# A change to a kernel

A Trainium2 kernel in raw Bass. Each change is traced through the code before it is run; then its result is given, and at the end why.

## The inputs

From the reference program:

~~~python
D_MODEL = 1024
BATCH = 1
SEQ = 512
DEPTH = 1
HEAD_DIM = 64
RWKV_HEADS = 8
RWKV_DIM = RWKV_HEADS * HEAD_DIM
LORA_W = 64
LORA_A = 64
LORA_G = 128
RWKV_COLS = 3 * RWKV_DIM + LORA_W + LORA_A + LORA_G
ATTN_PATTERNS = ((128, 1), (512, 4), (2048, 16))
ATTN_HEADS_PER_GROUP = 4
ATTN_HEADS = ATTN_HEADS_PER_GROUP * len(ATTN_PATTERNS)
ATTN_DIM = ATTN_HEADS * HEAD_DIM
ATTN_COLS = 3 * ATTN_DIM
ATTN_OUT_DIM = ATTN_HEADS_PER_GROUP * HEAD_DIM
ROT_DIM = HEAD_DIM // 4
ROPE_THETA = 500000.0
N_BRANCH = 2
IN_COLS = RWKV_COLS + ATTN_COLS + N_BRANCH * D_MODEL
MOE_GROUPS = 4
EXPERTS_PER_GROUP = 8
N_EXPERTS = MOE_GROUPS * EXPERTS_PER_GROUP
TOP_K_INNER = 2
D_EXPERT = D_MODEL // 2
MOE_BLOCK = 128
NORM_EPS = 1e-6
GN_EPS = 64e-5
DEPTH_2 = 2
CHUNK = 64
N_HEADS_A = 8
N_IDX_HEADS = 8
D_IDX = 64
TOPK_MAX = 256
Q_BLOCK = 128
N_HEADS_B = 8
N_PAST_CHUNKS = 8
BAND = (N_PAST_CHUNKS + 1) * CHUNK
REL_LO = -(CHUNK - 1)
REL_HI = 256
N_REL = REL_HI - REL_LO + 1
EPS = 1e-6
def setup_inputs(seed=0):
    out = dict(first_inputs(seed))
    for name, value in second_inputs(seed + 1).items():
        if name != "x":
            out[name + "_2"] = value
    return out
def setup_inputs(seed=0):
    import zlib
    import numpy as np
    out = dict(_drawn_inputs(seed))
    spreads = {}
    factors = {'gn_w': 2.832,
     'q_norm_g': 8.0,
     'k_norm_g': 8.0,
     'b_merge': 4.344,
     'b_router_group': 4.395,
     'b_router_expert': 3.527,
     'g_mix_2': 8.0,
     'b_in_2': 7.071,
     'qn_a_2': 8.0,
     'kn_a_2': 8.0,
     'qn_b_2': 8.0,
     'kn_b_2': 8.0,
     'rel_bias_2': 8.0,
     'g_ffn_2': 6.74}
    for name, (base, spread) in spreads.items():
        noise = np.random.default_rng([zlib.crc32(name.encode()), seed]).standard_normal(out[name].shape)
        drawn = base * np.exp(spread * noise) if base else spread * noise
        out[name] = jnp.asarray(drawn.astype(out[name].dtype))
    for name, factor in factors.items():
        out[name] = (out[name] * factor).astype(out[name].dtype)
    return out
~~~

## The kernel

This version passes the check below. Parts that the changes do not touch are left out, as marked.

~~~python
import itertools
from contextlib import ExitStack
import numpy as np
import concourse.bass as bass
from concourse import mybir
F32 = mybir.dt.float32
I32 = mybir.dt.int32
F32R = mybir.dt.float32r
BF16 = mybir.dt.bfloat16
ALU = mybir.AluOpType
# ... lines 11 to 17 stand in the diff
EPS = 1e-6
DECAY = float(np.exp(np.float64(-0.5)))
COLS = {}
_n = 0
# ... lines 22 to 37 left out
def constants():
# ... lines 39 to 60 left out
    half = np.arange(8, dtype=np.float32)
# ... lines 62 to 76 left out
    def up(self, name, *label, by=1):
        self.counts[name] = self.counts.get(name, 0) + by
        if label:
            self.also(name, *label)
        return self.handle(name), by
# ... lines 82 to 86 left out
    def at(self, *label):
        if not self.known:
            return None, 0
        name, value = self.known[label]
        return self.handle(name), value
    def now(self, name):
        return self.handle(name), self.counts.get(name, 0)
# ... lines 94 to 104 left out
class Engine:
    def __init__(self, e):
        self.e, self.seen = e, {}
    def wait_ge(self, sem, value):
        if value > 0 and self.seen.get(id(sem), 0) < value:
            self.seen[id(sem)] = value
            self.e.wait_ge(sem, value)
    def branch(self, flag):
        return self.e.If(self.e.value_load(flag, min_val=0, max_val=1024) > 0)
    def matmul(self, *a, **k):
        return self.e.matmul(*a, **k)
    def transpose(self, *a, **k):
        return self.e.transpose(*a, **k)
    def activation(self, *a, **k):
        return self.e.activation(*a, **k)
    def tensor_tensor(self, *a, **k):
        return self.e.tensor_tensor(*a, **k)
    def tensor_scalar(self, *a, **k):
        return self.e.tensor_scalar(*a, **k)
    def scalar_tensor_tensor(self, *a, **k):
        return self.e.scalar_tensor_tensor(*a, **k)
# ... lines 126 to 133 left out
    def reciprocal(self, *a, **k):
        return self.e.reciprocal(*a, **k)
# ... lines 136 to 160 left out
AT_CON, AT_COLB, AT_SMALL, AT_X, AT_H, AT_RING, AT_HALF, AT_FREE, TOP = (0, 1808, 2096, 2816, 6912, 15104, 19200, 25344,
                                                                       53200)
SIDE_BANKS = (4, 5, 6, 7)
GEMM_BANKS = (0, 1, 2, 3)
def program(nc, T, out):
    ctx = ExitStack()
    marks = Marks(nc, ctx)
    up, landed, also, at, now = marks.up, marks.landed, marks.also, marks.at, marks.now
    psum = ctx.enter_context(nc.psum_tensor("psum", [128, 8, 512], F32))
    def bank(i):
        return psum[:, i, :]
# ... lines 172 to 178 left out
    class Area:
        def __init__(self, lo, hi=TOP):
            self.lo, self.hi = lo, hi
        def __call__(self, name, *shape, dt=F32):
            self.lo += -self.lo % (16 if dt is F32R else 8)
            a = sb(name, self.lo, *shape, dt=dt)
            n = int(np.prod(shape))
            self.lo += n if dt is not BF16 else n // 2
            assert self.lo <= self.hi, (name, self.lo, self.hi)
            return a
    con = sb("con", AT_CON, NCONS)
    colb = sb("colb", AT_COLB, NCOLS)
# ... lines 191 to 196 stand in the diff
    t_pi = small("t_pi", 4, dt=I32)
    m_sum = small("m_sum", 48, 4)
    g8 = small("g8", 5)
    X = sb("X", AT_X, 4, 1024)
    hH, hL = sb("hH", AT_H, 8, 512, dt=F32R), sb("hL", AT_H + 4096, 8, 512, dt=F32R)
# ... lines 202 to 204 left out
    def K(name, lo=0, hi=None):
        o, w = CONS[name]
        return con[:, o + lo:o + (w if hi is None else hi)]
    def col(name, i, n=1):
        return colb[:, COLS[name][0] + i:COLS[name][0] + i + n]
    ident, ist = K("ident"), K("ist")
    tiles = []
# ... lines 212 to 232 left out
    LAST_WOVEN = len(tiles) - 1
# ... lines 234 to 240 left out
    G_proj, G_gate2, G_ffn = [], [], []
    for L in range(2):
# ... lines 243 to 254 left out
        part = []
# ... lines 256 to 260 left out
    LAST = len(tiles) - 1
# ... lines 262 to 294 left out
    spare = [rk(f"slot{i}", 512) for i in range(14)] + [sb(f"slot{14 + i}", AT_X + 512 * i, 512) for i in range(8)]
# ... lines 296 to 346 left out
    gg, aa = ([ex(f"{n}0", 512), sb(f"{n}1", EX_AT + 5120 + 512 * i, 512)] for i, n in enumerate(("gg", "aa")))
    aT = [sb(f"aT{u}", AT_HALF + 4096 + 512 * u, 4, 128) for u in range(2)]
    Gt = [sb(f"Gt{u}", EX_AT + 1024 * u, 1024) for u in range(2)]
    YH, YL = [sb(f"Y{n}", EX_AT + 2048 + 1024 * i, 1024, dt=F32R) for i, n in enumerate("HL")]
    SelT, row512 = sb("SelT", EX_AT + 7168, 512, dt=F32R), sb("row512", EX_AT + 7680, 8, 64)
    xnc = sb("xnc", EX_AT + 4096, 4, 1024)
    Sel32 = gg[0].rearrange("p (a b) -> p a b", a=4)
    LAST_PAIR = (0, 2, 4, 6, 1, 3, 5, 7)
# ... lines 355 to 361 stand in the diff
    rows = nc.dram_tensor("h_rows", [512, 1024], F32).ap()
    F_SLOTS, FULL_AT = (2, 3, 6), 7
    f_hT, f_xn, f_aF = sb("f_hT", W_AT[7], 8, 512), sb("f_xn", W_AT[0], 4, 1024), sb("f_aF", W_AT[1], 2, 4 * 512).rearrange("p u (a b) -> p u a b", a=4)
# ... lines 365 to 367 left out
    b2.lo = AT_FREE + 8192
    obH, obL, oaH, oaL = ([sb(f"{n}{j}", AT_FREE + 2048 * i + 512 * j, 512, dt=F32R) for j in range(4)]
                          for i, n in enumerate(("obH", "obL", "oaH", "oaL")))
    bias = sb("bias", AT_FREE + 5632, 4, 512)
# ... lines 372 to 380 left out
    n3_xn, n3_ht = sb("n3_xn", AT_FREE + 14336, 4, 1024), sb("n3_ht", AT_FREE + 18432, 2, 512)
# ... lines 382 to 388 left out
    gs = sb("gs", AT_FREE + 12288, 4, 512)
# ... lines 390 to 392 left out
    n4_xn, n4_ht = sb("n4_xn", AT_FREE, 4, 1024), sb("n4_ht", AT_FREE + 4096, 2, 512)
    TURN_BANKS, OUT_BANKS, GATE_BANKS = (4, 5), (6, 7), (2, 3)
    class Attention:
# ... lines 396 to 411 left out
        def last(self, u):
# ... lines 413 to 438 left out
    def attention1_order():
# ... lines 440 to 452 left out
        banks = {}
# ... lines 454 to 488 left out
    for L in range(2):
# ... lines 490 to 492 left out
    SLOT_PARTS = ((0, 2), (2, 16))
# ... lines 494 to 500 left out
        for n, (tag, ci, ch) in enumerate(WOVEN):
# ... lines 502 to 507 left out
        who, ci, ch = WOVEN[n]
# ... lines 509 to 522 left out
        after = {(0, 0): [("tables",)],
                 (0, 1): [("U", 0), ("shift", 12), ("shift", 13)],
                 (1, 0): [("x",)],
                 (1, 1): [("lora", 0, 0, 0)],
                 (1, 2): [("lora", 0, 0, 1), ("early", 0, 0, "cum")],
                 (1, 3): [("U", 1), ("lora", 0, 1, 0), ("shift", 4), ("kk", 0, "squares")],
# ... lines 529 to 537 left out
        for ci, ch in enumerate(G_rkv):
# ... lines 539 to 608 left out
    def head_steps(ci):
        norm = [("square", 0), ("square", 1), ("rsqrt",), ("scale", 0), ("scale", 1)]
# ... lines 611 to 623 left out
        for tb in range(1, 4):
# ... lines 625 to 629 left out
        for ci, ch in enumerate(G_proj[L]):
# ... lines 631 to 651 left out
        for c, ch in enumerate(G_gate2[L]):
# ... lines 653 to 664 left out
    def tensor_program(pe):
        free = {b: [] for b in range(8)}
        def clear(b):
            for label in free[b]:
                pe.wait_ge(*at(*label))
        def x_of(k):
            return hH[:, k, :], hL[:, k, :]
        def gemm(tag, ci, ch, banks, stay, pair, ready=None):
            for ti in range(len(ch.tiles)):
                yield from gemm_tile(tag, ci, ch, ti, banks, stay, pair, ready)
        def gemm_tile(tag, ci, ch, ti, banks, stay, pair, ready=None):
# ... lines 676 to 681 left out
        def gemm_bank(tag, ci, ch, ti, j, banks, stay, pair, ready=None):
# ... lines 683 to 690 left out
            for k in range(nk):
                if ready and j == 0:
                    pe.wait_ge(*at(*ready(k0 + k)))
# ... lines 694 to 708 left out
        def run(steps):
            for _ in steps:
                pass
        to_turn = []
        def norm(tag, xn):
            taken = "L" if tag == "n1" else "ht"
            for b in SIDE_BANKS:
                clear(b)
            for t in range(4):
                pe.wait_ge(*at(tag, "xn", t))
                for k in range(4):
                    i = pe.transpose(bank(SIDE_BANKS[k])[:, t * 128:(t + 1) * 128], xn[:, t, k * 128:(k + 1) * 128], ident)
# ... lines 721 to 731 stand in the diff
                i.then_inc(*up("norm_pe", tag, "turn", k))
                free[b] = [(tag, taken, k)]
                n -= 1
        def turn(tag, Z, j, b, ready, outs):
            clear(b)
            pe.wait_ge(*at(*ready))
            for t in range(4):
                i = pe.transpose(bank(b)[:, t * 128:(t + 1) * 128], Z[:, t, j * 128:(j + 1) * 128], ident)
            i.then_inc(*up("side_pe", tag, "turn", j))
# ... lines 741 to 957 left out
        def a1_score(u):
            kind, hp, b = UNITS1[u]
            banks = SCORE1[u % 2]
# ... lines 961 to 1016 left out
        def a1_spread(hp, what, b):
            clear(b)
            pe.wait_ge(*at("a1", "factors", hp))
            for r in range(4):
                for h in range(2):
                    i = pe.matmul(bank(b)[HP[h], r:512:4], {"FA": fA1, "FB": fB1}[what][:, hp, r, h:h + 1].to_broadcast([128, 64]),
                                  ident, start=True, stop=True)
# ... lines 1024 to 1033 left out
        def route():
# ... lines 1035 to 1037 left out
            for k in range(8):
# ... lines 1039 to 1041 left out
                half = slice(64 * (k % 2), 64 * (k % 2) + 36)
# ... lines 1043 to 1077 left out
        def slots(part):
            lo, hi = SLOT_PARTS[part]
# ... lines 1080 to 1207 left out
        def projection(L):
            tag, n_side = f"p{L}", 0
            ready = {"ki": "twice", "ka": "twice", "qi": "rope", "qa": "rope", "qb": "scale", "kb": "scale"}
            for step, *args in projection_order(L):
                if step == "tile":
                    ci, ti = args
                    run(gemm_tile(tag, ci, G_proj[L][ci], ti, GEMM_BANKS, "tokens", x_of, lambda k: (f"n3{L}", "L", k)))
                if step == "turn":
# ... lines 1216 to 1218 left out
                    Z = Zk if who in ("ki", "ka") else HEADS[who][0]
                    turn((tag, who), Z, j, b, (tag, who, ready[who]), [(tag, who, "o", j)])
                if step == "score":
# ... lines 1222 to 1229 left out
                    for h, b in enumerate(bs):
                        i = pe.matmul(bank(b)[:, 0:w], qiT[HP[h], hp, tb * 128:(tb + 1) * 128], kiT[HP[h], 0, 0:w],
                                      start=True, stop=True)
                        free[b] = [(tag, "relu", tb, 2 * hp + h)]
                    i.then_inc(*up("side_pe", tag, "score", tb, hp))
        def ffn(L):
# ... lines 1236 to 1245 stand in the diff
        handlers = {"rkv": rkv_tile, "kk": rw_kk, "lora": rw_lora, "values": rw_values, "prep": rw_prep, "bonus": rw_bonus,
                    "loop": rw_loop, "gated": rw_gated, "turned": rw_turned, "gemm": rw_gemm,
                    "turn": a1_turn, "mods": lambda: modulation(0)}
# ... lines 1249 to 1253 left out
        handlers |= {"score": a1_score, "turn1": a1_turn1, "out1": a1_out, "joint": a1_joint, "permute": a1_permute,
                     "spread": a1_spread}
# ... lines 1256 to 1276 left out
                experts_for_all()
        for x in LAST_PAIR:
            scatter(15, x)
# ... lines 1280 to 1286 stand in the diff
                    pe.wait_ge(*at(f"p{L}", who, "o", j))
            pe.wait_ge(*at(f"p{L}", "ka", "o", 0))
            gates = beside(L)
            for t in attention(A2[L]):
                for step, _, c, *x in gates.get(t, []):
                    if step == "gates":
                        gemm_bank(f"m2_{L}", ("g", c), G_gate2[L][c], *x, GATE_BANKS, "weights", x_of)
                if t == A2[L].lag:
                    pe.wait_ge(*at(f"p{L}", "va"))
# ... lines 1296 to 1302 stand in the diff
        def split_to(n, last=LAST_WOVEN):
            while done[0] <= min(n, last):
                m = done[0]
                ac.wait_ge(*at("tile_in", m))
                if half_before[m] is not None:
                    ac.wait_ge(*at("tile", half_before[m]))
                ac.activation(tile_view(halfH[half_of[m]], m), tile_view(ring[ring_of[m]], m),
                              COPY).then_inc(*up("split_act", "hsplit", m))
                done[0] += 1
        def ahead(ch, last=LAST_WOVEN):
            split_to(ch.tiles[-1][0] + 2, last)
        def by_lane(t):
            if t == 4:
                o, x = aa[0].rearrange("q (t p) -> q t p", t=4), xn2[:, :, 0:1024:8]
            else:
                ac.wait_ge(*at("n2", "xn", t))
                o = xnc[:, t, 128:1024].rearrange("q (k p) -> q k p", k=7)
                x = xn2[:, t, :].rearrange("q (p k) -> q k p", k=8)[:, 1:8, :]
            ac.activation(o, x, COPY).then_inc(*up("moe_act", "xnc", t))
        def norm(tag, xn, ht, scale, ready, first_tile, last):
            ac.wait_ge(*at("eps"))
            ac.activation(n_one, eps, SQRT).then_inc(*up("norm_act"))
            for t in range(4):
                ac.wait_ge(*at(*ready(t)))
                ac.activation(xn[:, t, :], X[:, t, :], SQUARE, scale=1.0 / 32,
                              accum_out=n_ss[:, t:t + 1]).then_inc(*up("norm_act", tag, "sq", t))
                if t >= 2:
                    lo, hi = (0, 3) if t == 2 else (3, 4)
                    ac.wait_ge(*now("norm_act"))
                    ac.activation(n_rs[:, lo:hi], n_ss[:, lo:hi], SQRT,
                                  bias=eps).then_inc(*up("norm_act", tag, "root", lo))
            ac.wait_ge(*at(tag, "rs", 0))
            ac.wait_ge(*now("norm_act"))
            ac.activation(xn[:, 2, :], X[:, 2, :], COPY, scale=n_rs[:, 2:3]).then_inc(*up("norm_act", tag, "xn", 2))
            if tag == "n2":
                for k in range(1, 8, 2):
                    ac.wait_ge(*at(tag, "turn", k))
                    ac.activation(hT[:, k, :], bank(SIDE_BANKS[k % 4]), COPY,
                                  scale=scale(k)).then_inc(*up("norm_act", tag, "ht", k))
                by_lane(0)
                ac.wait_ge(*at("lgT_zero"))
                ac.wait_ge(*at("logits"))
                ac.activation(lgT[64:100, :], bank(1)[64:100, :], COPY).then_inc(*up("moe_act", "lgT", 1))
                for t in range(1, 5):
                    by_lane(t)
                return
            split_to(first_tile, last)
            for k in range(8):
                if ht is None:
                    ac.wait_ge(*at(tag, "turn", k))
                    i = ac.activation(hH[:, k, :], bank(SIDE_BANKS[k % 4]), COPY, scale=scale(k))
                else:
# ... lines 1355 to 1360 stand in the diff
            for n, o in enumerate((sn, cs)):
                ac.wait_ge(*at(tag, "angle", n))
                ac.activation(o, o, ACT.Sin).then_inc(*up("hd_act", tag, "sin", n))
        def rw_kk(pr, x):
            if x == "root":
                ac.wait_ge(*at("kk_sum", pr))
                ac.activation(kk_n.rearrange("p t h -> p (t h)"), bank(Y_BANK)[:, 0:8], SQRT).then_inc(*up("rw_act", "kk_sqrt", pr))
        def rw_lora(pr, d, n):
            name = ("lw", "a")[n]
            ac.wait_ge(*at("pe", pr, d, name))
            ac.activation(SL[d][name], bank(ADA_BANK), SIG,
                          bias=col(("wd0", "ag0")[n], 4 * d + pr)).then_inc(*up(f"rw_act{d}", "ev", pr, d, name))
        def rw_values(pr):
# ... lines 1374 to 1378 left out
            ac.activation(Vn[pr % 2], bank(ADA_BANK), COPY).then_inc(*up("rw_act", "Vn", pr))
        def rw_early(pr, d, x):
            A, s = f"rw_act{d}", SL[d]
            if x == "cum":
                ac.wait_ge(*at("ev", pr, d, "cum"))
                ac.activation(s["e1"], s["cum"], EXP, scale=-DECAY).then_inc(*up(A, "ev", pr, d, "e1"))
                ac.activation(s["e3"], s["cum"], EXP, scale=DECAY).then_inc(*up(A, "ev", pr, d, "e3"))
            if x == "cl":
                ac.wait_ge(*at("ev", pr, d, "cl"))
                ac.activation(s["lw"], s["lw"], EXP, scale=-DECAY).then_inc(*up(A, "ev", pr, d, "elw"))
        def rw_prep(pr, d, i):
            if 5 <= i < 8:
# ... lines 1391 to 1393 left out
                ac.activation(piece(d, name), bank(CHAIN_BANKS[d][i % 2]),
                              COPY).then_inc(*up(f"rw_act{d}", "ev", pr, d, name))
            elif i >= 14 and PRODS[i - 14][0] in BY_ACT:
                name = PRODS[i - 14][0]
                ac.wait_ge(*at("pe", pr, d, name))
                ac.activation(piece(d, name), bank(CHAIN_BANKS[d][i % 2]),
                              COPY).then_inc(*up(f"rw_act{d}", "ev", pr, d, name))
        def rw_norming(pr, i):
            if i == 4:
                ac.wait_ge(*at("var_ms", pr))
                ac.activation(var, var, SQRT).then_inc(*up("rw_act", "var_root", pr))
        def rw_turned(pr):
            ac.wait_ge(*at("y_turned", pr))
            ac.activation(yH[pr], bank(CHAIN_BANKS[1][1]), COPY).then_inc(*up("rw_act", "yH", pr))
# ... lines 1408 to 1411 left out
        def rw_spill(n, j):
            tag, ci, ch = WOVEN[n]
            ac.wait_ge(*at(tag, ci, j))
            if tag in "qk":
# ... lines 1416 to 1420 left out
                ac.activation(Zst[:, j, 0:ch.w], b, COPY).then_inc(*up("ev_act", "a1", tag, ci, "z", j))
                ac.activation(b, b, SQUARE).then_inc(*up("ev_act", "a1", tag, ci, "sq", j))
                return
            o = staged(ch.w)
            ac.activation(o, bank(GEMM_BANKS[j])[:, 0:ch.w], COPY).then_inc(*up("ev_act", tag, ci, "out", j))
# ... lines 1426 to 1460 left out
        def root(tag, who, ss):
# ... lines 1462 to 1472 left out
        def attention(A):
            for t in range(A.n + A.lag + 5):
                yield t
                if t < A.n and A.last(t):
# ... lines 1477 to 1480 left out
                    for h in range(2):
                        S = A.S[:, n % A.n_s, h, 0:A.width[n]]
                        ac.activation(S, S, EXP, bias=A.nm[:, n % A.n_s, h:h + 1],
                                      accum_out=A.l[:, n % 8, h:h + 1]).then_inc(*up("at_act", A.tag, "e", n, h))
# ... lines 1485 to 1508 left out
        def merge(tag, biases, last):
            plan, wo = merges[tag]
            g, mF = mbuf[tag[0:2]]
            for n, (half, second, br, prod) in enumerate(plan):
# ... lines 1513 to 1515 left out
                for cb in range(4):
                    ac.activation(g[n][:, cb, :], g[n][:, cb, :], SIG,
                                  bias=biases(8 * br + half * 4 + cb)).then_inc(*up("ev_act", tag, "gate", n, cb))
# ... lines 1519 to 1525 left out
        def experts():
# ... lines 1527 to 1530 left out
            for j in range(16):
# ... lines 1532 to 1541 left out
                for n in range(2):
# ... lines 1543 to 1545 left out
                    ac.activation(YH[:, n * 512:(n + 1) * 512], bank(2 + n), COPY,
                                  scale=gslot[:, j:j + 1]).then_inc(*up("moe_act", "YH", j, n))
# ... lines 1548 to 1553 left out
        def experts_for_all():
            ac.wait_ge(*at("flag"))
            known = dict(ac.seen)
            with ac.branch(flag[0:1, 0:1]):
                for m in range(128):
# ... lines 1559 to 1562 left out
                    ac.activation(gg[m % 2], bank(b), SIG).then_inc(*up("f_act", "f_sig", m))
# ... lines 1564 to 1598 left out
        def gate_kept(L, c, j):
# ... lines 1600 to 1603 left out
            ac.activation(stage2[m % 2], bank(GATE_BANKS[j]), COPY).then_inc(*up("ev_act", tag, ("g", c), "out", j))
# ... lines 1605 to 1607 left out
        def ffn(L):
            tag = f"f{L}"
            for part, (ups, nk, down) in enumerate(G_ffn[L]):
                for n, (c0, w, (gate, upw)) in enumerate(ups):
                    nb, d0 = w // 128, sum(x[1] for x in ups[:n]) // 128
                    ahead(gate, LAST)
                    for cb in range(nb):
                        ac.wait_ge(*at(tag, ("g", part, n), cb))
                        if n:
# ... lines 1617 to 1623 stand in the diff
                        ac.wait_ge(*at(tag, "a", part, d0 + cb))
                        if part:
                            ac.wait_ge(*at(tag, ("d", 0, 1), 3))
                        ac.activation(aH[:, d0 + cb, :], gs[:, cb, :],
                                      COPY).then_inc(*up("ev_act", tag, "aH", part, d0 + cb))
                for ch in down:
                    ahead(ch, LAST)
        for t in (1, 3):
            ac.dma_start(X[:, t, :], T["x"][0, t * 128:(t + 1) * 128, :]).then_inc(*landed(f"x{t}", "x_in", t))
        norm("n1", n1_xn, None, lambda k: col("norm1", k), lambda t: ("x_in", t), 0, LAST_WOVEN)
        ac.wait_ge(*at("consts"))
        ac.activation(cact, col("c", 0, 8), SIG).then_inc(*up("ev_act", "c_sig"))
        def rkv_tile(ci, ti):
            split_to(G_rkv[ci].tiles[ti][0] + 2)
        def rkv_out(ci):
            for cb in range(G_rkv[ci].w // 128):
                j = G_rkv[ci].c0 // 128 + cb
                ac.wait_ge(*at("rkv", ci, cb))
                ac.activation(U[:, j, 1:513], bank(GEMM_BANKS[cb]), COPY).then_inc(*up("ev_act", "U", j))
                also("ev_act", "rkv", ci, "out", cb)
        def x_ready():
            ac.wait_ge(*at("us", 13))
            ac.activation(US[0:64, 12, :], US[0:64, 12, :], ACT.Tanh).then_inc(*up("rw_act"))
            ac.activation(US[:, 13, :], US[:, 13, :], SIG).then_inc(*up("rw_act", "x_ready"))
# ... lines 1648 to 1655 left out
        def a1_exp(u):
            ac.wait_ge(*at("a1", "nm", u))
            for h in range(2):
                ac.activation(S1[:, u % NS1, h, :], S1[:, u % NS1, h, :], EXP, bias=nm1[:, u, h:h + 1],
                              accum_out=l1[:, u, h:h + 1]).then_inc(*up("at_act", "a1", "e", u, h))
        def a1_turn1(u, b):
# ... lines 1662 to 1664 left out
            ac.activation(PT1[:, u % NP1, :, :].rearrange("p h x -> p (h x)"), bank(b),
                          COPY).then_inc(*up("at_act", "a1", "pt", u))
        def a1_joint_out(hp, b):
            ac.wait_ge(*at("a1", "joint", hp))
            ac.activation(J1[hp], bank(b), COPY).then_inc(*up("at_act", "a1", "J", hp))
        def a1_factors(hp):
            ac.wait_ge(*at("a1", "less", hp))
            ac.activation(fA1[:, hp, :, :], fA1[:, hp, :, :], EXP).then_inc(*up("at_act", "a1", "shrink", hp))
        def a1_spread_out(hp, what, b):
            if what == "FB":
                ac.wait_ge(*at("a1", "spread", "FB", hp))
                ac.activation(FB1[hp], bank(b), COPY).then_inc(*up("at_act", "a1", "FB", hp))
        def a1_keep(hp):
            ac.wait_ge(*at("a1", "o", 4 * hp + 3))
            ac.activation(OA1[hp], bank(OUT_BANKS[hp]), COPY).then_inc(*up("at_act", "a1", "OA", hp))
        def a1_finish(hp):
            ac.wait_ge(*at("a1", "oF", hp))
            ac.activation(oH[hp], oF1, COPY).then_inc(*up("at_act", "a1", "oH", ("g", hp)))
# ... lines 1683 to 1685 left out
        for step, *args in attention1_order():
            if step in handlers:
                handlers[step](*args)
            if (step, *args) == ("step", N1 + 2):
                split_to(LAST_WOVEN + 1, FIRST_OF_SECOND - 1)
        merge("m1", lambda n: col("bm", n), FIRST_OF_SECOND - 1)
# ... lines 1692 to 1707 stand in the diff
        def split_to(n, last=LAST_WOVEN):
            while done[0] <= min(n, last):
                m = done[0]
                ve.wait_ge(*at("hsplit", m))
                ve.tensor_tensor(tile_view(halfL[half_of[m]], m), tile_view(ring[ring_of[m]], m),
                                 tile_view(halfH[half_of[m]], m).bitcast(F32), SU).then_inc(*up("split_dve", "lsplit", m))
                done[0] += 1
                if beside_ffn[0]:
                    next(beside_ffn[0], None)
        def ahead(ch, last=LAST_WOVEN):
            split_to(ch.tiles[-1][0] + 2, last)
        def norm(tag, xn, ht, scale, shift, first_tile, last):
            D = "norm_dve"
            for lo, hi, ts in ((0, 3, (0, 1)), (3, 4, (3,))):
                ve.wait_ge(*at(tag, "root", lo))
                ve.reciprocal(n_rs[:, lo:hi], n_rs[:, lo:hi]).then_inc(*up(D, tag, "rs", lo))
                ve.wait_ge(*now(D))
                for t in ts:
                    ve.tensor_scalar(xn[:, t, :], X[:, t, :], n_rs[:, t:t + 1], None, M).then_inc(*up(D, tag, "xn", t))
            if tag == "n2":
                for k in range(0, 8, 2):
                    ve.wait_ge(*at(tag, "turn", k))
                    ve.tensor_scalar(hT[:, k, :], bank(SIDE_BANKS[k % 4]), scale(k), None,
                                     M).then_inc(*up(D, tag, "ht", k))
                return
            split_to(first_tile, last)
            for what, k in (("ht", 0), ("ht", 1), ("L", 0), ("ht", 2), ("L", 1), ("ht", 3), ("L", 2), ("L", 3), ("ht", 4),
                            ("ht", 5), ("L", 4), ("ht", 6), ("L", 5), ("ht", 7), ("L", 6), ("L", 7)):
                if what == "ht" and shift is not None:
                    ve.wait_ge(*at(tag, "turn", k))
                    if k > 1:
                        ve.wait_ge(*at(tag, "L", k - 2))
                    ve.tensor_scalar(ht[:, k % 2, :], bank(SIDE_BANKS[k % 4]), scale(k), shift(k), M,
                                     AD).then_inc(*up(D, tag, "ht", k))
                if what == "L":
                    ve.wait_ge(*at(tag, "H", k))
                    if shift is None:
                        i = ve.scalar_tensor_tensor(out=hL[:, k, :], in0=bank(SIDE_BANKS[k % 4]), scalar=scale(k),
                                                    in1=hH[:, k, :].bitcast(F32), op0=M, op1=SU)
# ... lines 1747 to 1752 stand in the diff
            D = "hd_dve"
            ve.wait_ge(*at(tag, "pos_in"))
            ve.tensor_copy(t_pf, t_pi).then_inc(*up(D))
# ... lines 1756 to 1760 left out
            for n, o in enumerate((sn, cs)):
# ... lines 1762 to 1764 left out
                ve.tensor_scalar(t_k, t_k, 12582912.0, None, SU).then_inc(*up(D))
# ... lines 1766 to 1931 left out
                    ve.tensor_scalar(Sn, bn, end, None, M).then_inc(*up(D, "S", pr, d, s))
# ... lines 1933 to 1975 left out
        def a1_sum(who, ci, t):
            Z, H = a1_z(ci)
# ... lines 1978 to 1980 left out
        def a1_ms(who, ci):
            Z, H = a1_z(ci)
            ve.wait_ge(*now(H_))
            ve.tensor_scalar(z_ss[:, :, 0:H], z_ss[:, :, 0:H], 1.0 / 64, EPS, M, AD).then_inc(*up(H_, "a1", who, ci, "ms"))
        def a1_scale(who, ci, t):
            Z, H = a1_z(ci)
# ... lines 1987 to 1992 left out
        def a1_gain(who, ci):
            ve.wait_ge(*at("gqk_in"))
            Z, H = a1_z(ci)
            gained(Z, H, z_g[who])
        def a1_rope_(who, ci, half):
            for n in range(2):
                ve.wait_ge(*at("t1", "sin", n))
            Z, H = a1_z(ci)
# ... lines 2001 to 2029 left out
        def rope(tag, who, Z, H, tmp, half=None):
            nt, ts = (4, slice(0, 4)) if half is None else (2, slice(2 * half, 2 * half + 2))
# ... lines 2032 to 2054 left out
        def attention(A):
            D = "at_dve"
            for t in range(A.n + A.lag + 5):
                if t < A.n:
# ... lines 2059 to 2072 left out
                    for h in range(2):
                        ve.tensor_tensor_reduce(out=A.S[:, s, h, lo:hi], in0=bank(A.score_banks[t % 2][h])[:, 0:hi - lo],
                                                in1=job["pieces"][i][2][h], scale=1.0,
                                                scalar=A.mx[:, s, i - 1, h:h + 1] if i else SENT, op0=AD, op1=MX,
                                                accum_out=A.mx[:, s, i, h:h + 1]).then_inc(*up(D, A.tag, "fill", t, h))
# ... lines 2078 to 2144 left out
        def first(o, n, w, mx, ix):
            ve.wait_ge(*now(O_))
            ve.tensor_tensor(n, o, repeat_rows(ix, 4), M).then_inc(*up(O_))
            ve.wait_ge(*now(O_))
            ve.tensor_reduce(mx, n, AX, MX).then_inc(*up(O_))
            ve.wait_ge(*now(O_))
            ve.tensor_tensor(n, n, repeat_cols(mx, w), ALU.is_equal).then_inc(*up(O_))
            ve.wait_ge(*now(O_))
            ve.tensor_tensor(o, o, n, M).then_inc(*up(O_))
        def route():
            ve.tensor_scalar(ix4, K("iota", 0, 4), -1.0, 4.0, M, AD).then_inc(*up(O_))
            ve.tensor_copy(sums16[:, 0, :], K("before")).then_inc(*up(O_))
# ... lines 2157 to 2202 left out
        def selected(part):
            lo, hi = (2 * x for x in SLOT_PARTS[part])
# ... lines 2205 to 2208 left out
        def slot_tokens(part):
            lo, hi = SLOT_PARTS[part]
# ... lines 2211 to 2267 left out
        def added(j, x):
# ... lines 2269 to 2273 left out
            ve.tensor_tensor(xs, xs, bank(rows_bank(j, x)), AD).then_inc(*up(O_, "added", j, x))
# ... lines 2275 to 2349 left out
        def modulated(L):
            D = "side_dve"
            if L:
                ve.wait_ge(*at("f0", "x", 1, 1, 3))
                ve.wait_ge(*at("mod_out", 0))
                ve.wait_ge(*at("mods", 1))
            ve.wait_ge(*now(D))
            ve.tensor_tensor(mod, bank(GEMM_BANKS[0])[:, 0:48] if L else mods, col(f"bada{L}", 0, 48), AD).then_inc(*up(D, "mod", L))
            ve.wait_ge(*now(D))
            for o, lo, g in ((scm, 8, "gmix"), (scf, 32, "gffn")):
                ve.tensor_scalar(o, mod[:, lo:lo + 8], 1.0, None, AD).then_inc(*up(D))
                ve.wait_ge(*now(D))
                ve.tensor_tensor(o, o, col(f"{g}{L}", 0, 8), M).then_inc(*up(D))
            ve.wait_ge(*now(D))
        def projection(L):
            tag, n_side, n_r, D = f"p{L}", 0, 0, H_
            for step, *args in projection_order(L):
                who = args[0] if args else None
                Z, H, _ = HEADS.get(who, (None, None, None))
# ... lines 2369 to 2400 left out
                if step == "twice":
                    ve.wait_ge(*now(D))
                    if who == "ka":
                        ve.wait_ge(*at((tag, "ki"), "turn", 0))
# ... lines 2405 to 2446 left out
        def ffn(L):
            tag, D = f"f{L}", "ev_dve"
            beside_ffn[0] = None if L else modulation(1)
            for part, (ups, nk, down) in enumerate(G_ffn[L]):
                for n, (c0, w, (gate, upw)) in enumerate(ups):
                    nb, d0 = w // 128, sum(x[1] for x in ups[:n]) // 128
# ... lines 2453 to 2465 stand in the diff
                        ve.wait_ge(*at(tag, "aH", part, d0 + cb))
                        ve.tensor_tensor(aL[:, d0 + cb, :], gs[:, cb, :], aH[:, d0 + cb, :].bitcast(F32),
                                         SU).then_inc(*up(D, tag, "aL", part, d0 + cb))
# ... lines 2469 to 2475 stand in the diff
                                      tag, ("d", part, n), "out", tb)
                        i.then_inc(*up(D, tag, "x", part, n, tb))
        ve.wait_ge(*at("consts"))
        ve.memset(eps, EPS).then_inc(*up("norm_dve", "eps"))
# ... lines 2480 to 2484 left out
        norm("n1", n1_xn, None, lambda k: col("norm1", k), None, 0, LAST_WOVEN)
# ... lines 2486 to 2501 left out
        def a1_fill(u):
# ... lines 2503 to 2508 left out
            for h in range(2):
                ve.tensor_tensor_reduce(out=S1[:, u % NS1, h, :], in0=bank(SCORE1[u % 2][h])[:, 0:256],
                                        in1=toe[:, MASK1[b]:MASK1[b] + 256] if kind == "near" else toe[:, 384:640],
                                        scale=1.0, scalar=SENT if kind == "near" else was1[:, hp, b, 2 * h:2 * h + 1], op0=AD,
                                        op1=MX, accum_out=mx1[:, u, h:h + 1]).then_inc(*up(D1, "a1", "fill", u, h))
# ... lines 2514 to 2519 left out
        def a1_factors(hp):
# ... lines 2521 to 2523 left out
            ve.tensor_tensor(A, was1[:, hp, :, 0:4:2], mx1[:, u0:u0 + 4, :], SU).then_inc(*up(D1, "a1", "less", hp))
# ... lines 2525 to 2530 left out
            ve.reciprocal(B, B).then_inc(*up(D1))
            ve.wait_ge(*now(D1))
            ve.tensor_tensor(A, A, B, M).then_inc(*up(D1, "a1", "factors", hp))
        def a1_spread_out(hp, what, b):
            if what == "FA":
                ve.wait_ge(*at("a1", "spread", "FA", hp))
                ve.wait_ge(*at("a1", "OA", hp))
                ve.tensor_tensor(OA1[hp], OA1[hp], bank(b), M).then_inc(*up(D1, "a1", "FA", hp))
        def a1_finish(hp):
            ve.wait_ge(*at("a1", "o", 8 + 4 * hp + 3))
            ve.wait_ge(*at("a1", "FB", hp))
            ve.tensor_tensor(FB1[hp], FB1[hp], bank(OUT_BANKS[hp]), M).then_inc(*up(D1, "a1", "added", hp))
# ... lines 2543 to 2545 left out
            ve.tensor_tensor(oL[hp], oF1, oH[hp].bitcast(F32), SU).then_inc(*up(D1, "a1", "oL", ("g", hp)))
# ... lines 2547 to 2549 left out
        for step, *args in attention1_order():
            if step in handlers:
                handlers[step](*args)
            if (step, *args) == ("step", N1 + 2):
                split_to(LAST_WOVEN + 1, FIRST_OF_SECOND - 1)
        merge("m1", FIRST_OF_SECOND - 1)
        norm("n2", xn2, None, lambda k: col("norm2", k), None, None, None)
# ... lines 2557 to 2566 stand in the diff
            projection(L)
            gates = beside(L)
            for t in attention(A2[L]):
                for step, _, c, *x in gates.get(t, []):
                    if step == "gates" and x[1] == 0:
                        split_to(G_gate2[L][c].tiles[x[0]][0] + 2, LAST)
                if t < 16:
                    top(L, t)
# ... lines 2575 to 2582 stand in the diff
        po.dma_start(colb, T["cols"]).then_inc(*landed("consts", "consts"))
        po.dma_start(lora[0:64, :, :], T["w_decay_up"][0].rearrange("d k n -> k d n")).then_inc(*landed("lora"))
        po.dma_start(lora[64:128, :, :], T["a_gate_up"][0].rearrange("d k n -> k d n")).then_inc(*landed("lora"))
        po.dma_start(gup, T["g_up"][0]).then_inc(*landed("lora"))
        for h in range(2):
            for buf, src in ((gnw, "gnw"), (gnb, "gnb")):
                row = T[src][h:h + 1, :].to_broadcast([64, 256]).rearrange("p (a b) -> p a b", a=4)
# ... lines 2590 to 2593 left out
        for who, src in (("q", "q_norm_g"), ("k", "k_norm_g")):
            po.dma_start(z_g[who], T[src][:, 0:16].to_broadcast([128, 16])).then_inc(*landed("gqk"))
# ... lines 2596 to 2620 left out
        po.dma_start(X, T["x"][0].rearrange("(t p) d -> p t d", p=128)).then_inc(*landed("x_again", "x_again"))
# ... lines 2622 to 2642 left out
        for L in range(2):
            tag = f"p{L}"
            po.wait_ge(*at(f"n3{L}", "L", 7))
            for n, name in enumerate(("qn_a_2", "kn_a_2")):
                po.dma_start(gn[:, n, :], T[name][L:L + 1, 0:16].to_broadcast([128, 16])).then_inc(*landed("gn"))
# ... lines 2648 to 2765 left out
        for tb in range(4):
# ... lines 2767 to 2802 left out
    for L in range(2):
# ... lines 2804 to 2836 left out
~~~

## The check

Each version is built for the chip and then run in the instruction-level simulator with its race detector on. The run must end, and the outputs must be finite and agree with the reference within bounds. A version can fail by a data race, a semaphore race, a deadlock, NaN or inf, wrong values, a read of memory that it has not written, or a refusal by the build. The simulator fills memory that was never written with NaN and refuses most reads of bytes that still belong to an earlier tile.

## Change 1, to the kernel above

~~~diff
--- before.py
+++ after.py
@@ -11,7 +11,7 @@
 ACT = mybir.ActivationFunctionType
 AX = mybir.AxisListType.X
 M, AD, SU, MX = ALU.mult, ALU.add, ALU.subtract, ALU.max
-COPY, EXP, SIG, SQRT, SQUARE = ACT.Copy, ACT.Exp, ACT.Sigmoid, ACT.Sqrt, ACT.Square
+COPY, EXP, SIG, SQRT, SQUARE, IDENT = ACT.Copy, ACT.Exp, ACT.Sigmoid, ACT.Sqrt, ACT.Square, ACT.Identity
 NEG = -1e30
 SENT = -3e38
 SLOTS = 64
@@ -191,6 +191,7 @@
     small = Area(AT_SMALL, AT_X)
     cact, mods, flag = small("cact", 8), small("mods", 48), small("flag", 1, dt=I32)
     n_ss, n_rs, eps, n_one = small("n_ss", 4), small("n_rs", 4), small("eps", 1), small("n_one", 1)
+    n_s0 = small("n_s0", 4)
     mod, scm, scf = small("mod", 48), small("scm", 8), small("scf", 8)
     cs, sn, t_pf, t_ang, t_k = (small("cs", 4, 8), small("sn", 4, 8), small("t_pf", 4), small("t_ang", 4, 8),
                                 small("t_k", 4, 8))
@@ -355,7 +356,7 @@
     def rows_bank(j, x):
         if j < 15 and x == 7:
             return 0
-        return 6 + (x // 2 if j == 15 else x) % 2
+        return x // 2 % 2 if j == 15 else 6 + x % 2
     def turn_bank(j):
         return 7 if j else 6
     n2 = col("norm2p", 0, 8)
@@ -721,11 +722,30 @@
                     if t == 3:
                         i.then_inc(*up("norm_pe", tag, "turn", k))
                         free[SIDE_BANKS[k]] = [(tag, taken, k)]
-            to_turn.extend((tag, taken, xn, k) for k in range(4, 8))
+            to_turn.extend((tag, taken, xn, k, SIDE_BANKS) for k in range(4, 8))
+        def raw_norm(tag, banks, spare, first):
+            for b in banks:
+                clear(b)
+            for t in range(4):
+                pe.wait_ge(*at(*first(t)))
+                for k in range(4):
+                    i = pe.transpose(bank(banks[k])[:, t * 128:(t + 1) * 128], X[:, t, k * 128:(k + 1) * 128], ident)
+                    if t == 3:
+                        i.then_inc(*up("norm_pe", tag, "turn", k))
+                        free[banks[k]] = [(tag, "ht", k)]
+            clear(spare)
+            for t in range(4):
+                pe.wait_ge(*at(tag, "rs", t // 3 * 3))
+                i = pe.matmul(bank(spare)[:, t * 128:(t + 1) * 128], n_rs[:, t:t + 1].to_broadcast([128, 128]), ident,
+                              start=True, stop=True)
+                if t >= 2:
+                    i.then_inc(*up("norm_pe", tag, "spread", t - 2))
+            free[spare] = [(tag, "RS", 1)]
+            to_turn.extend((tag, "ht", X, k, banks) for k in range(4, 8))
         def turn_up_to(last, n=4):
             while to_turn and n and to_turn[0][3] <= last:
-                tag, taken, xn, k = to_turn.pop(0)
-                b = SIDE_BANKS[k - 4]
+                tag, taken, xn, k, banks = to_turn.pop(0)
+                b = banks[k - 4]
                 clear(b)
                 for t in range(4):
                     i = pe.transpose(bank(b)[:, t * 128:(t + 1) * 128], xn[:, t, k * 128:(k + 1) * 128], ident)
@@ -1236,10 +1256,10 @@
             tag = f"f{L}"
             for part, (ups, nk, down) in enumerate(G_ffn[L]):
                 for n, (c0, w, (gate, upw)) in enumerate(ups):
-                    run(gemm(tag, ("g", part, n), gate, GEMM_BANKS, "weights", x_of, lambda k: (f"n4{L}", "L", k)))
-                    run(gemm(tag, ("u", part, n), upw, SIDE_BANKS, "weights", x_of))
+                    run(gemm(tag, ("g", part, n), gate, SIDE_BANKS, "weights", x_of, lambda k: (f"n4{L}", "L", k)))
+                    run(gemm(tag, ("u", part, n), upw, GEMM_BANKS, "weights", x_of))
                 for n, ch in enumerate(down):
-                    run(gemm(tag, ("d", part, n), ch, (GEMM_BANKS, SIDE_BANKS)[n], "tokens",
+                    run(gemm(tag, ("d", part, n), ch, (SIDE_BANKS, GEMM_BANKS)[n], "tokens",
                              lambda k: (aH[:, k, :], aL[:, k, :]), lambda k, part=part: (tag, "aL", part, k)))
         pe.wait_ge(*at("consts"))
         norm("n1", n1_xn)
@@ -1280,7 +1300,7 @@
         for L in range(2):
             if L:
                 modulation(1)
-            norm(f"n3{L}", n3_xn)
+            raw_norm(f"n3{L}", SIDE_BANKS, GEMM_BANKS[3], lambda t, L=L: ("f0", "x", 1, 0, t) if L else ("added", 15, 2 * t))
             projection(L)
             for who in ("qa", "qb", "kb"):
                 for j in range(4):
@@ -1296,7 +1316,7 @@
                     pe.wait_ge(*at(f"p{L}", 5, "out", 3))
             merge(f"m2_{L}", lambda k: (oaH[k], oaL[k]), lambda k: (obH[k], obL[k]),
                   lambda k: (f"a2{L}", "oL", ("a", k)), lambda k: (f"a2{L}", "oL", ("b", k)))
-            norm(f"n4{L}", n4_xn)
+            raw_norm(f"n4{L}", GEMM_BANKS, SIDE_BANKS[3], lambda t, L=L: (f"m2_{L}", "x", 0, t))
             ffn(L)
     def scalar_program(ac):
         done = [0]
@@ -1355,6 +1375,28 @@
                     ac.wait_ge(*at(tag, "ht", k))
                     i = ac.activation(hH[:, k, :], ht[:, k % 2, :], COPY)
                 i.then_inc(*up("norm_act", tag, "H", k))
+                if k == 3:
+                    split_to(first_tile + 2, last)
+        def raw_norm(tag, xn, ht, shift, spare, first, second, first_tile, last):
+            ac.wait_ge(*at("eps"))
+            ac.activation(n_one, eps, SQRT).then_inc(*up("norm_act"))
+            for half, ready, o in ((0, first, n_s0), (1, second, n_ss)):
+                for t in range(4):
+                    ac.wait_ge(*at(*ready(t)))
+                    cs_ = slice(512 * half, 512 * half + 512)
+                    ac.activation(xn[:, t, cs_], X[:, t, cs_], SQUARE, scale=1.0 / 32,
+                                  accum_out=o[:, t:t + 1]).then_inc(*up("norm_act", tag, "sq", half, t))
+            ac.wait_ge(*at(tag, "sum", 0))
+            ac.activation(n_rs[:, 0:3], n_ss[:, 0:3], SQRT).then_inc(*up("norm_act", tag, "root", 0))
+            ac.wait_ge(*at(tag, "sq", 1, 3))
+            ac.activation(n_rs[:, 3:4], n_ss[:, 3:4], SQRT, bias=n_s0[:, 3:4]).then_inc(*up("norm_act", tag, "root", 3))
+            for n, ts in enumerate((slice(0, 384), slice(384, 512))):
+                ac.wait_ge(*at(tag, "spread", n))
+                ac.activation(xn[:, 0, ts], bank(spare)[:, ts], COPY).then_inc(*up("norm_act", tag, "RS", n))
+            split_to(first_tile, last)
+            for k in range(8):
+                ac.wait_ge(*at(tag, "ht", k))
+                ac.activation(hH[:, k, :], ht[:, k % 2, :], IDENT, bias=shift(k)).then_inc(*up("norm_act", tag, "H", k))
                 if k == 3:
                     split_to(first_tile + 2, last)
         def rope_tables(tag):
@@ -1617,7 +1659,7 @@
                             ac.wait_ge(*at(tag, "aL", part, d0 - 4 + cb))
                         elif part:
                             ac.wait_ge(*at(tag, "aL", 0, 8 + cb))
-                        ac.activation(gs[:, cb, :], bank(GEMM_BANKS[cb]),
+                        ac.activation(gs[:, cb, :], bank(SIDE_BANKS[cb]),
                                       SIG).then_inc(*up("ev_act", tag, "sig", part, n, cb))
                     ahead(upw, LAST)
                     for cb in range(nb):
@@ -1692,16 +1734,18 @@
         norm("n2", xn2, None, lambda k: col("norm2", k), lambda t: ("m1", ("w", 1), "out", t), None, None)
         experts()
         for L in range(2):
-            norm(f"n3{L}", n3_xn, n3_ht, None, lambda t, L=L: ("f0", "x", 1, 1, t) if L else ("added", 15, 2 * t + 1),
-                 G_proj[L][0].tiles[0][0], LAST)
+            raw_norm(f"n3{L}", n3_xn, n3_ht, lambda k: mod[:, k:k + 1], GEMM_BANKS[3],
+                     lambda t, L=L: ("f0", "x", 1, 0, t) if L else ("added", 15, 2 * t),
+                     lambda t, L=L: ("f0", "x", 1, 1, t) if L else ("added", 15, 2 * t + 1), G_proj[L][0].tiles[0][0], LAST)
             projection(L)
             gates = beside(L)
             for t in attention(A2[L]):
                 for step, *x in gates.get(t, []):
                     (gate_tile if step == "gates" else gate_kept)(*x)
             merge(f"m2_{L}", lambda n, L=L: col(f"bg{L}", n), LAST)
-            norm(f"n4{L}", n4_xn, n4_ht, None, lambda t, L=L: (f"m2_{L}", "x", 1, t), G_ffn[L][0][0][0][2][0].tiles[0][0],
-                 LAST)
+            raw_norm(f"n4{L}", n4_xn, n4_ht, lambda k: mod[:, 24 + k:25 + k], SIDE_BANKS[3],
+                     lambda t, L=L: (f"m2_{L}", "x", 0, t), lambda t, L=L: (f"m2_{L}", "x", 1, t),
+                     G_ffn[L][0][0][0][2][0].tiles[0][0], LAST)
             ffn(L)
     def vector_program(ve):
         done, beside_ffn = [0], [None]
@@ -1747,6 +1791,34 @@
                     else:
                         i = ve.tensor_tensor(hL[:, k, :], ht[:, k % 2, :], hH[:, k, :].bitcast(F32), SU)
                     i.then_inc(*up(D, tag, "L", k))
+                if (what, k) == ("L", 3):
+                    split_to(first_tile + 2, last)
+        def raw_norm(tag, xn, ht, scale, shift, banks, first_tile, last, between=None):
+            D = "norm_dve"
+            ve.wait_ge(*at(tag, "sq", 0, 3))
+            ve.tensor_scalar(n_s0, n_s0, EPS, None, AD).then_inc(*up(D))
+            ve.wait_ge(*now(D))
+            ve.wait_ge(*at(tag, "sq", 1, 2))
+            ve.tensor_tensor(n_ss[:, 0:3], n_ss[:, 0:3], n_s0[:, 0:3], AD).then_inc(*up(D, tag, "sum", 0))
+            for lo, hi in ((0, 3), (3, 4)):
+                ve.wait_ge(*at(tag, "root", lo))
+                ve.reciprocal(n_rs[:, lo:hi], n_rs[:, lo:hi]).then_inc(*up(D, tag, "rs", lo))
+            if between is not None:
+                between()
+            split_to(first_tile, last)
+            ve.wait_ge(*at(tag, "RS", 1))
+            for what, k in (("ht", 0), ("ht", 1), ("L", 0), ("ht", 2), ("L", 1), ("ht", 3), ("L", 2), ("L", 3), ("ht", 4),
+                            ("ht", 5), ("L", 4), ("ht", 6), ("L", 5), ("ht", 7), ("L", 6), ("L", 7)):
+                if what == "ht":
+                    ve.wait_ge(*at(tag, "turn", k))
+                    if k > 1:
+                        ve.wait_ge(*at(tag, "L", k - 2))
+                    ve.scalar_tensor_tensor(out=ht[:, k % 2, :], in0=bank(banks[k % 4]), scalar=scale(k), in1=xn[:, 0, 0:512],
+                                            op0=M, op1=M).then_inc(*up(D, tag, "ht", k))
+                else:
+                    ve.wait_ge(*at(tag, "H", k))
+                    ve.scalar_tensor_tensor(out=hL[:, k, :], in0=ht[:, k % 2, :], scalar=shift(k),
+                                            in1=hH[:, k, :].bitcast(F32), op0=AD, op1=SU).then_inc(*up(D, tag, "L", k))
                 if (what, k) == ("L", 3):
                     split_to(first_tile + 2, last)
         def rope_tables(tag):
@@ -2453,13 +2525,13 @@
                     ahead(gate, LAST)
                     for cb in range(nb):
                         ve.wait_ge(*at(tag, "sig", part, n, cb))
-                        ve.tensor_tensor(gs[:, cb, :], gs[:, cb, :], bank(GEMM_BANKS[cb]),
+                        ve.tensor_tensor(gs[:, cb, :], gs[:, cb, :], bank(SIDE_BANKS[cb]),
                                          M).then_inc(*up(D, tag, ("g", part, n), "out", cb))
                     ahead(upw, LAST)
                     for cb in range(nb):
                         ve.wait_ge(*at(tag, ("u", part, n), cb))
                         ve.wait_ge(*at(tag, ("g", part, n), "out", cb))
-                        ve.tensor_tensor(gs[:, cb, :], gs[:, cb, :], bank(SIDE_BANKS[cb]),
+                        ve.tensor_tensor(gs[:, cb, :], gs[:, cb, :], bank(GEMM_BANKS[cb]),
                                          M).then_inc(*up(D, tag, ("u", part, n), "out", cb))
                         also(D, tag, "a", part, d0 + cb)
                     for cb in range(nb):
@@ -2469,7 +2541,7 @@
                 for n, ch in enumerate(down):
                     ahead(ch, LAST)
                     for tb in range(4):
-                        b = bank((GEMM_BANKS, SIDE_BANKS)[n][tb])
+                        b = bank((SIDE_BANKS, GEMM_BANKS)[n][tb])
                         ve.wait_ge(*at(tag, ("d", part, n), tb))
                         ve.wait_ge(*at("gt_in", L, 1))
                         i = gated_add(X[:, tb, 512 * n:512 * n + 512], b, gts[1][:, 512 * n:512 * n + 512], tb % 2,
@@ -2557,10 +2629,8 @@
         route()
         experts()
         for L in range(2):
-            if L:
-                modulated(L)
-            norm(f"n3{L}", n3_xn, n3_ht, lambda k: scm[:, k:k + 1], lambda k: mod[:, k:k + 1],
-                 G_proj[L][0].tiles[0][0], LAST)
+            raw_norm(f"n3{L}", n3_xn, n3_ht, lambda k: scm[:, k:k + 1], lambda k: mod[:, k:k + 1], SIDE_BANKS,
+                     G_proj[L][0].tiles[0][0], LAST, (lambda: modulated(1)) if L else None)
             if L == 0:
                 for n in range(2):
                     ve.wait_ge(*at("t2", "sin", n))
@@ -2575,8 +2645,8 @@
                 if t == 15:
                     chosen(L)
             merge(f"m2_{L}", LAST)
-            norm(f"n4{L}", n4_xn, n4_ht, lambda k: scf[:, k:k + 1], lambda k: mod[:, 24 + k:25 + k],
-                 G_ffn[L][0][0][0][2][0].tiles[0][0], LAST)
+            raw_norm(f"n4{L}", n4_xn, n4_ht, lambda k: scf[:, k:k + 1], lambda k: mod[:, 24 + k:25 + k], GEMM_BANKS,
+                     G_ffn[L][0][0][0][2][0].tiles[0][0], LAST)
             ffn(L)
     def pool_program(po):
         po.dma_start(con, T["con"]).then_inc(*landed("consts"))
~~~

### Trace

1. The hunks in order.
- Constants: `IDENT` is added.
- `n_s0`: four new floats in the small area.
- `rows_bank`: slot 15 moves from banks 6/7 to 0/1.
- PE: `raw_norm` transposes raw X, spreads `n_rs` into a `spare` bank, and queues k = 4..7 with their own bank tuple.
- PE `ffn`: gate and first down take SIDE_BANKS (4..7); up and second down take GEMM_BANKS (0..3).
- PE calls: n3 uses banks 4..7 with spare 3; n4 uses banks 0..3 with spare 7.
- ACT `raw_norm`: squares by halves, roots, RS copies, and H with a bias; `sig` reads SIDE_BANKS; calls are changed.
- DVE `raw_norm`: sum, reciprocals, optional `modulated(1)`, then ht and L; FFN banks are swapped; calls are changed.

2. Are the arithmetic and `n_s0` sound? ACT writes `n_s0[:, t]` from columns 0:512 and `n_ss[:, t]` from 512:1024, each with scale 1/32, so each pair sums to the mean over 1024. DVE waits `sq,0,3`, adds EPS to all four columns of `n_s0`, waits `now(D)`, waits `sq,1,2`, then adds columns 0:3 and raises `sum,0`. Root 0 waits `sum,0`. Root 3 uses `bias=n_s0[:, 3:4]`; ACT has already passed `sum,0`, which DVE raises after the EPS add has completed, and `sq,1,3` is waited for explicitly. Every read has a prior write.

3. Does the spread give the right factor? The stationary operand is `n_rs[:, t:t+1].to_broadcast([128, 128])` and the moving one is `ident`, so out[i, j] = n_rs[j, t], a row factor for token 128t + j on every partition. Transposed X has tokens along the free axis, so `bank * scale * xn[:, 0, 0:512]` is the normalised value times gain. H adds the shift; L is `(ht + shift) - hH`. The values agree with the old formula.

4. Are the operands legal? The ht instruction has one PSUM tensor, `bank(banks[k % 4])`, and one SBUF tensor, `xn`; L has two SBUF tensors starting at partition 0. ACT takes a per-partition bias operand. Nothing illegal is visible.

5. Could PE read the second half of X too early? For k = 4, `turn_up_to` calls `clear(b)`, which waits `ht,0`. DVE reaches ht 0 after `RS,1`, which needs `spread,1`, `rs,3`, `root,3` and `sq,1,3`. ACT waited for `second(3)` before that last square. For n3 at L = 1 this is `f0,x,1,1,3`. The chain holds for the last trip, k = 7, too.

6. Does X half 0 arrive in time? For n3 at L = 0, PE waits `added,15,2t`: x = 0, 2, 4, 6. LAST_PAIR schedules those four first. At L = 1 it waits `f0,x,1,0,t`, and for n4 `m2_L,x,0,t`. The merge lines that raise the latter are left out, though its label form matches the previously used `x,1,t`.

7. Are the swapped FFN banks consistent? The gate GEMM writes 4..7; `sig` and DVE's first product read SIDE_BANKS. The up GEMM writes 0..3, and DVE's second product reads GEMM_BANKS. Both down tuples are swapped on PE and DVE. For n4, the queued transposes use 0..3 while the gate runs in 4..7, and clearing bank 7 waits `RS,1`. For n3, the projection's bank 3 is likewise held by `RS,1`.

8. Does `modulated(1)` moved into `between` deadlock or clash? PE issues `modulation(1)` before its `raw_norm`, so `mods,1` does not depend on the new waits. DVE reads bank 0 there; `raw_norm` at n3 writes only banks 4..7 and 3. ACT reads `mod` in H only after ht, which follows `modulated` on DVE and its closing `now(D)` wait. The previous readers of `mod` precede f0's end.

9. Early squares write `xn` sooner than before. Take n4: `n4_xn` covers AT_FREE to +4096, overlapping obH and obL. Is anything there still being read when `x,0,t` is raised? The merge bodies are left out, so where its product operand sits is not shown. The old code already wrote `xn[:, 0]` after `x,1,0`, with later token blocks still running; this makes an overlap less likely without closing every column. No failure is shown here.

10. Bank `spare`, cycle by cycle. PE:
`i = pe.matmul(bank(spare)[:, t * 128:(t + 1) * 128], ...)`; at t = 2 it raises `spread,0`; then t = 3 waits only `at(tag, "rs", 3)`.
ACT:
`ac.wait_ge(*at(tag, "spread", 0))`, then it copies `bank(spare)[:, 0:384]`.
Columns 0:384 and 384:512 are disjoint bytes, yet all 512 fp32 are one 2 KiB bank over all four quadrants. Is the t = 3 write ordered with the first copy?

11. Follow it at n3, L = 0, spare 3. ACT issues root 0 and root 3 before either RS copy. DVE finishes `rs,0`, then waits root 3 and raises `rs,3`, with no dependence on `RS,0`. PE therefore has the t = 3 wait met soon after t = 0..2, and nothing in `raw_norm` makes it wait for `RS,0`. Its `clear(spare)` ran before t = 0. In the other direction, ACT's first copy waits `spread,0` only, not `spread,1`. Neither order is enforced.

12. The likely schedule makes them meet. `rs,3` trails `rs,0` by one tiny reciprocal once root 3 is done, while PE performs three 128-column matmuls first. The t = 3 matmul can then start directly behind t = 2, as ACT starts its 384-column read. The Trainium skill's PSUM page says a TensorE write and a ScalarE read of the same bank × quadrant collide even at disjoint columns, and that software must guard by bank and quadrant. Partitions 0..127 cover every quadrant on both sides, so neither partition nor column separation closes this.

13. Do neighbours hide the conflict? Transposes into the four main banks raise their semaphore only at t = 3, so those reads start after all four writes. The FFN reads whole banks after their labels. The spread alone publishes a partly filled bank. It recurs in all four `raw_norm` calls, spares 3, 7, 3, 7.

14. `rows_bank`: slot 15 now alternates banks 0 and 1 in both parities, and DVE's `added` uses the same function, so writer and reader agree. The scatter body with its clear is left out. Freeing 6 and 7 lets the n3 transposes begin early.

15. Weighing. Values, operand forms and wait chains come out consistent. The fault found is the spare bank: PE's t = 3 matmul and ACT's first RS copy have no order and share a bank in every quadrant. It is met at the first n3, before any later suspicion. The residual doubt is whether disjoint columns are reported as a conflict; the hardware rule says they collide. The forecast is a data race by PSUM bank conflict.

Verdict before the run: it fails with a data race (chance of passing: 42 in 100).

### Result

The version failed with a data race.

~~~text
PsumBankConflict: PSUM bank conflict (core 0): Activation READ(psum) and the earlier PE WRITE(psum) both use PSUM bank 3, partitions 0-31, and nothing orders them: the earlier instruction is PE instruction #7397 and engine Activation is only synchronized with PE instructions through #7396.
Prior Instruction I-12107 :  PE Matmult wait:S[norm_dve]>=27 out=[dt.float32@psum_set+1920:[[4096, 128], [1, 128]]] in=[dt.float32@con_49_set:[[1808, 128], [1, 128]], dt.float32@n_rs_55_set+3:[[4, 128], [0, 128]]] start_tensor_calc=True stop_tensor_calc=True tile_size=(128, 128) tile_position=(0, 0)  update:S[norm_pe]++1
Current Instruction I-28405 : ACT Activation wait:S[norm_pe]>=21 out=[dt.float32@n3_xn_278_set:[[4096, 128], [1, 384]]] in=[dt.float32@psum_set+1536:[[4096, 128], [1, 384]], 0, 1, 0] func=ActivationFunctionType.Copy  update:S[norm_act]++1
~~~

## Trying a fix

Steps 10 to 13 found this fault. Bank 3 is the spare of the first n3; PE #7397, waiting on `norm_dve`, is its t = 3 matmul (offset 1920), and the ACT copy of 384 columns, waiting on `norm_pe` >= 21, knows PE only through #7396, t = 2. Both copies must wait for `spread` 1.

~~~diff
--- before.py
+++ after.py
@@ -1392,5 +1392,5 @@
             ac.activation(n_rs[:, 3:4], n_ss[:, 3:4], SQRT, bias=n_s0[:, 3:4]).then_inc(*up("norm_act", tag, "root", 3))
             for n, ts in enumerate((slice(0, 384), slice(384, 512))):
-                ac.wait_ge(*at(tag, "spread", n))
+                ac.wait_ge(*at(tag, "spread", 1))
                 ac.activation(xn[:, 0, ts], bank(spare)[:, ts], COPY).then_inc(*up("norm_act", tag, "RS", n))
             split_to(first_tile, last)
~~~

Both copies now follow the t = 3 matmul, so PE has finished with the spare bank before ACT reads it, in all four calls. No cycle arises: `spread` 1 needs `rs` 3, which needs root 3, and ACT issues that root before the copies. No count or space changes. The risk left is a second fault hidden behind the first: the early half squares over `xn`, or the exchanged FFN banks beside the left-out `modulation(1)` and merge lines. Chance of passing: 72 in 100.

The patched version passed the check.

The run confirms that copies held until `spread` 1 satisfy the race detector; the patched version was not run on a chip. The patch cures the fault. It gives up the first copy's early start, since that copy now waits for `rs` 3 as well, and leaves the label `spread` 0 without a printed reader. "Both copies must wait for `spread` 1" is too strong: ordering the t = 3 matmul after `RS` 0 would also separate the pair.

## Why change 1 failed

The rule that decides the case is in the Trainium skill's PSUM page: accesses by two engines to one bank and quadrant have to be ordered, whatever the columns.

Before the change there was no spread bank. `norm` applied `n_rs` per token straight from SBUF, and its transposes signalled each bank only at t = 3, after the last write.

A chip would be harmed whenever the two overlap: that page reports error 1004 and wrong data for colliding reads. How often they overlap is not run.

The trace in hindsight. Steps 10 to 12 decided it: `spread,0` publishes a bank into which t = 3 may still write. Recounted, three matmuls of 128 columns fill the 384 that the first copy reads, and the four calls do use spares 3, 7, 3, 7.

The failing run settles the doubt in step 15: disjoint columns are reported. Steps 6, 9 and 14 rested partly on left-out lines (merge and scatter bodies). The patched version keeps those parts, and the simulator raised nothing on them; for the chip they stay open. No second fault was asserted, and none showed.

To carry over. When a change signals a consumer after only part of a PSUM bank is filled, check that the remaining TensorE writes to that bank and quadrant are ordered with the consumer's read. Disjoint columns do not separate them; a later signal, a wait of the remaining writes for that read, or a different bank does.
